# Expert stage: the top-k search of the next unit split into three parts and spread over the gather groups of the current unit, on VectorE

A Trainium2 kernel in raw Bass, reviewed for correctness before it was run.

## The reference

~~~python
import jax
import jax.numpy as jnp
from jax import lax
import numpy as np
D_MODEL = 1024
BATCH = 1
SEQ = 1024
DEPTH = 1
DEC_BATCH = 8
DEC_SEQ = 4
PAST_LEN = 8192
PAGE_SIZE = 128
NORM_EPS = 1e-5
HEAD_DIM = 64
N_Q_HEADS = 8
N_KV_HEADS = 2
Q_PER_KV = N_Q_HEADS // N_KV_HEADS
ATTN_WIDTH = N_Q_HEADS * HEAD_DIM
KV_WIDTH = N_KV_HEADS * HEAD_DIM
WINDOW = 128
ATTN_BLOCK = WINDOW
ROT_DIM = HEAD_DIM // 4
ROPE_THETA = 500000.0
ATTN_SCALE = HEAD_DIM ** -0.5
RWKV_HEADS = 8
RWKV_HEAD_DIM = 64
RWKV_WIDTH = RWKV_HEADS * RWKV_HEAD_DIM
DECAY_LORA = 32
AAA_LORA = 32
GATE_LORA = 96
GN_EPS = 64e-5
RWKV_COLS = 3 * RWKV_WIDTH + DECAY_LORA + AAA_LORA + GATE_LORA
RWKV_SPLITS = (RWKV_WIDTH, 2 * RWKV_WIDTH, 3 * RWKV_WIDTH, 3 * RWKV_WIDTH + DECAY_LORA,
               3 * RWKV_WIDTH + DECAY_LORA + AAA_LORA)
OFF_Q = 0
OFF_K = OFF_Q + ATTN_WIDTH
OFF_V = OFF_K + KV_WIDTH
OFF_B = OFF_V + KV_WIDTH
OFF_GATE = OFF_B + RWKV_COLS
IN_WIDTH = OFF_GATE + 2 * D_MODEL
N_KEYS = 128
N_EXPERTS = N_KEYS * N_KEYS
PEER_HEADS = 8
PEER_TOPK = 16
D_KEY = 256
D_KEY_HALF = D_KEY // 2
PEER_BLOCK = 128
kernel_name = "hybrid_swa_rwkv7_peer_step"
def rms_norm(x, g):
    xf = x.astype(jnp.float32)
    y = xf * lax.rsqrt(jnp.mean(xf * xf, axis=-1, keepdims=True) + NORM_EPS)
    return (y * g.astype(jnp.float32)).astype(x.dtype)
def rope_partial(x, pos):
    half = ROT_DIM // 2
    inv_freq = ROPE_THETA ** (-jnp.arange(half, dtype=jnp.float32) / half)
    ang = pos.astype(jnp.float32)[:, None] * inv_freq[None, :]
    cos = jnp.cos(ang)[:, None, :]
    sin = jnp.sin(ang)[:, None, :]
    xf = x.astype(jnp.float32)
    x1, x2, rest = xf[..., :half], xf[..., half:ROT_DIM], xf[..., ROT_DIM:]
    out = jnp.concatenate([x1 * cos - x2 * sin, x2 * cos + x1 * sin, rest], axis=-1)
    return out.astype(x.dtype)
def sink_softmax(s, sinks, mask):
    s = jnp.where(mask, s, -jnp.inf)
    sink_col = jnp.broadcast_to(sinks.astype(jnp.float32)[:, :, None, None], s.shape[:-1] + (1,))
    p = jax.nn.softmax(jnp.concatenate([s, sink_col], axis=-1), axis=-1)
    return p[..., :-1]
def window_attn_prompt(q, k, v, sinks):
    b, t = q.shape[:2]
    nb = t // ATTN_BLOCK
    qb = q.reshape(b, nb, ATTN_BLOCK, N_KV_HEADS, Q_PER_KV, HEAD_DIM)
    def band(z):
        zb = z.reshape(b, nb, ATTN_BLOCK, N_KV_HEADS, HEAD_DIM)
        prev = jnp.pad(zb, ((0, 0), (1, 0), (0, 0), (0, 0), (0, 0)))[:, :-1]
        return jnp.concatenate([prev, zb], axis=2)
    kb, vb = band(k), band(v)
    s = jnp.einsum("bnqkgd,bnskd->bnkgqs", qb, kb).astype(jnp.float32) * ATTN_SCALE
    i = jnp.arange(ATTN_BLOCK)[:, None]
    j = jnp.arange(2 * ATTN_BLOCK)[None, :]
    diff = ATTN_BLOCK + i - j
    blk = jnp.arange(nb)[:, None, None]
    mask = (diff >= 0) & (diff < WINDOW) & ((blk > 0) | (j >= ATTN_BLOCK))
    p = sink_softmax(s, sinks, mask[:, None, None])
    o = jnp.einsum("bnkgqs,bnskd->bnqkgd", p.astype(vb.dtype), vb)
    return o.reshape(b, t, ATTN_WIDTH)
def window_attn_sample(q, k, v, cache_k, cache_v, sinks):
    b, t = q.shape[:2]
    n_past = cache_k.shape[1]
    keys = jnp.concatenate([cache_k.astype(k.dtype), k], axis=1)
    vals = jnp.concatenate([cache_v.astype(v.dtype), v], axis=1)
    s = jnp.einsum("bqkgd,bskd->bkgqs", q, keys).astype(jnp.float32) * ATTN_SCALE
    i = jnp.arange(t)[:, None]
    j = jnp.arange(n_past + t)[None, :]
    diff = n_past + i - j
    mask = (diff >= 0) & (diff < WINDOW)
    p = sink_softmax(s, sinks, mask)
    o = jnp.einsum("bkgqs,bskd->bqkgd", p.astype(vals.dtype), vals).reshape(b, t, ATTN_WIDTH)
    return o, keys[:, t:], vals[:, t:]
def _wkv_step(S, inp):
    r, w, k, v, kk, bb = inp
    sa = jnp.einsum("bhij,bhj->bhi", S, kk)
    S = S * w[:, :, None, :] - sa[..., None] * bb[:, :, None, :] + v[..., None] * k[:, :, None, :]
    return S, jnp.einsum("bhij,bhj->bhi", S, r)
def rwkv7_time_mix(p, wkv0, shift0, lp):
    f32 = jnp.float32
    b, t, _ = p.shape
    prev = jnp.concatenate([shift0[:, None].astype(p.dtype), p[:, :-1]], axis=1)
    xm = p + lp["shift_mu"] * (prev - p)
    r, k, v, wl, al, gl = jnp.split(xm, RWKV_SPLITS, axis=-1)
    w_log = -jax.nn.softplus(-(lp["w0"] + jnp.tanh(wl) @ lp["w2"]).astype(f32)) - 0.5
    a = jax.nn.sigmoid((lp["a0"] + al @ lp["a2"]).astype(f32))
    g = jax.nn.sigmoid(gl) @ lp["g2"]
    def heads(z):
        return z.astype(f32).reshape(z.shape[:-1] + (RWKV_HEADS, RWKV_HEAD_DIM))
    r, k, v, a = heads(r), heads(k), heads(v), heads(a)
    decay = heads(jnp.exp(-jnp.exp(w_log)))
    kk = k * heads(lp["k_k"])
    kk = kk * lax.rsqrt(jnp.maximum(jnp.sum(kk * kk, axis=-1, keepdims=True), 1e-24))
    k = k * (1.0 + (a - 1.0) * heads(lp["k_a"]))
    xs = tuple(jnp.moveaxis(z, 1, 0) for z in (r, decay, k, v, kk, kk * a))
    wkv_t, y = lax.scan(_wkv_step, wkv0.astype(f32), xs)
    y = jnp.moveaxis(y, 0, 1)
    mean = jnp.mean(y, axis=-1, keepdims=True)
    var = jnp.mean(jnp.square(y - mean), axis=-1, keepdims=True)
    y = (y - mean) * lax.rsqrt(var + GN_EPS) * heads(lp["ln_x_w"]) + heads(lp["ln_x_b"])
    y = y + jnp.sum(r * k * lp["r_k"].astype(f32), axis=-1, keepdims=True) * v
    y = y.reshape(b, t, RWKV_WIDTH) * g.astype(f32)
    return y.astype(p.dtype), wkv_t, p[:, -1]
def peer_ffn(x, w_query, sub_keys, expert_u, expert_v):
    m = x.shape[0]
    pad = (-m) % PEER_BLOCK
    xb = jnp.pad(x, ((0, pad), (0, 0))).reshape(-1, PEER_BLOCK, D_MODEL)
    n_cand = PEER_TOPK * PEER_TOPK
    def block(xt):
        q = (xt @ w_query).reshape(PEER_BLOCK, PEER_HEADS, 2, D_KEY_HALF)
        s = jnp.einsum("thcd,hcnd->thcn", q, sub_keys).astype(jnp.float32)
        sv, si = lax.top_k(s, PEER_TOPK)
        cand_s = (sv[:, :, 0, :, None] + sv[:, :, 1, None, :]).reshape(PEER_BLOCK, PEER_HEADS, n_cand)
        cand_i = (si[:, :, 0, :, None] * N_KEYS + si[:, :, 1, None, :]).reshape(PEER_BLOCK, PEER_HEADS, n_cand)
        best_s, best_pos = lax.top_k(cand_s, PEER_TOPK)
        idx = jnp.take_along_axis(cand_i, best_pos, axis=-1)
        gate = jax.nn.softmax(best_s, axis=-1)
        u = expert_u[idx]
        v = expert_v[idx]
        act = jax.nn.gelu(jnp.einsum("thkd,td->thk", u, xt).astype(jnp.float32), approximate=False)
        return jnp.einsum("thk,thkd->td", (gate * act).astype(v.dtype), v)
    y = lax.map(block, xb)
    return y.reshape(-1, D_MODEL)[:m].astype(x.dtype)
def hybrid_layer(x, pos, lp, win_k, win_v, wkv0, shift0):
    b, t, _ = x.shape
    h = rms_norm(x, lp["norm1_g"])
    proj = h @ lp["w_in"] + lp["b_in"]
    q = rope_partial(proj[..., OFF_Q:OFF_K].reshape(b, t, N_Q_HEADS, HEAD_DIM), pos)
    k = rope_partial(proj[..., OFF_K:OFF_V].reshape(b, t, N_KV_HEADS, HEAD_DIM), pos)
    v = proj[..., OFF_V:OFF_B].reshape(b, t, N_KV_HEADS, HEAD_DIM)
    q = q.reshape(b, t, N_KV_HEADS, Q_PER_KV, HEAD_DIM)
    sinks = lp["attn_sinks"].reshape(N_KV_HEADS, Q_PER_KV)
    if win_k is None:
        att = window_attn_prompt(q, k, v, sinks)
        keep = min(WINDOW, t)
        new_k, new_v = k[:, t - keep:], v[:, t - keep:]
    else:
        att, new_k, new_v = window_attn_sample(q, k, v, win_k, win_v, sinks)
    rw, wkv_t, shift_t = rwkv7_time_mix(proj[..., OFF_B:OFF_GATE], wkv0, shift0, lp)
    gate_a = jax.nn.sigmoid(proj[..., OFF_GATE:OFF_GATE + D_MODEL])
    gate_b = jax.nn.sigmoid(proj[..., OFF_GATE + D_MODEL:])
    merged = gate_a * (att @ lp["w_up_a"]) + gate_b * (rw @ lp["w_up_b"])
    x = x + merged @ lp["w_o"]
    h2 = rms_norm(x, lp["norm2_g"]).reshape(b * t, D_MODEL)
    x = x + peer_ffn(h2, lp["w_query"], lp["sub_keys"], lp["expert_u"], lp["expert_v"]).reshape(b, t, D_MODEL)
    return x, new_k.astype(x.dtype), new_v.astype(x.dtype), wkv_t.astype(x.dtype), shift_t
def setup_inputs(seed: int = 0) -> dict:
    key = jax.random.key(seed)
    ks = iter(jax.random.split(key, 32))
    f32 = jnp.float32
    def nrm(shape, scale):
        return jax.random.normal(next(ks), shape, f32) * scale
    L = DEPTH
    win = min(WINDOW, PAST_LEN)
    return {
        "x_prompt": nrm((BATCH, SEQ, D_MODEL), 1.0),
        "x_sample": nrm((DEC_BATCH, DEC_SEQ, D_MODEL), 1.0),
        "cache_win_k": nrm((L, DEC_BATCH, win, N_KV_HEADS, HEAD_DIM), 1.0),
        "cache_win_v": nrm((L, DEC_BATCH, win, N_KV_HEADS, HEAD_DIM), 1.0),
        "state_wkv": nrm((L, DEC_BATCH, RWKV_HEADS, RWKV_HEAD_DIM, RWKV_HEAD_DIM), 0.3),
        "state_shift": nrm((L, DEC_BATCH, RWKV_COLS), 1.0),
        "norm1_g": 1.0 + nrm((L, D_MODEL), 0.05),
        "w_in": nrm((L, D_MODEL, IN_WIDTH), D_MODEL ** -0.5),
        "b_in": nrm((L, IN_WIDTH), 0.02),
        "attn_sinks": nrm((L, N_Q_HEADS), 0.5),
        "shift_mu": jax.random.uniform(next(ks), (L, RWKV_COLS), f32),
        "w0": nrm((L, RWKV_WIDTH), 0.5) - 0.5,
        "w2": nrm((L, DECAY_LORA, RWKV_WIDTH), 0.1 * DECAY_LORA ** -0.5),
        "a0": nrm((L, RWKV_WIDTH), 0.3),
        "a2": nrm((L, AAA_LORA, RWKV_WIDTH), 0.1 * AAA_LORA ** -0.5),
        "g2": nrm((L, GATE_LORA, RWKV_WIDTH), GATE_LORA ** -0.5),
        "k_k": 0.85 + nrm((L, RWKV_WIDTH), 0.05),
        "k_a": 1.0 + nrm((L, RWKV_WIDTH), 0.05),
        "r_k": nrm((L, RWKV_HEADS, RWKV_HEAD_DIM), 0.1),
        "ln_x_w": 1.0 + nrm((L, RWKV_WIDTH), 0.05),
        "ln_x_b": nrm((L, RWKV_WIDTH), 0.02),
        "w_up_a": nrm((L, ATTN_WIDTH, D_MODEL), ATTN_WIDTH ** -0.5),
        "w_up_b": nrm((L, RWKV_WIDTH, D_MODEL), RWKV_WIDTH ** -0.5),
        "w_o": nrm((L, D_MODEL, D_MODEL), D_MODEL ** -0.5),
        "norm2_g": 1.0 + nrm((L, D_MODEL), 0.05),
        "w_query": nrm((L, D_MODEL, PEER_HEADS * D_KEY), D_MODEL ** -0.5),
        "sub_keys": nrm((L, PEER_HEADS, 2, N_KEYS, D_KEY_HALF), D_KEY_HALF ** -0.5),
        "expert_u": nrm((L, N_EXPERTS, D_MODEL), D_MODEL ** -0.5),
        "expert_v": nrm((L, N_EXPERTS, D_MODEL), (PEER_HEADS * PEER_TOPK) ** -0.5),
        "final_norm_g": 1.0 + nrm((D_MODEL,), 0.05),
    }
def reference(x_prompt, x_sample, cache_win_k, cache_win_v, state_wkv, state_shift, norm1_g, w_in, b_in,
              attn_sinks, shift_mu, w0, w2, a0, a2, g2, k_k, k_a, r_k, ln_x_w, ln_x_b, w_up_a, w_up_b, w_o,
              norm2_g, w_query, sub_keys, expert_u, expert_v, final_norm_g):
    pos_p = jnp.arange(x_prompt.shape[1])
    pos_s = PAST_LEN + jnp.arange(x_sample.shape[1])
    hp, hs = x_prompt, x_sample
    pk, pv, pw, psh, sk, sv, sw, ssh = [], [], [], [], [], [], [], []
    for l in range(DEPTH):
        lp = dict(norm1_g=norm1_g[l], w_in=w_in[l], b_in=b_in[l], attn_sinks=attn_sinks[l],
                  shift_mu=shift_mu[l], w0=w0[l], w2=w2[l], a0=a0[l], a2=a2[l], g2=g2[l], k_k=k_k[l],
                  k_a=k_a[l], r_k=r_k[l], ln_x_w=ln_x_w[l], ln_x_b=ln_x_b[l], w_up_a=w_up_a[l],
                  w_up_b=w_up_b[l], w_o=w_o[l], norm2_g=norm2_g[l], w_query=w_query[l],
                  sub_keys=sub_keys[l], expert_u=expert_u[l], expert_v=expert_v[l])
        wkv0 = jnp.zeros((x_prompt.shape[0], RWKV_HEADS, RWKV_HEAD_DIM, RWKV_HEAD_DIM), jnp.float32)
        shift0 = jnp.zeros((x_prompt.shape[0], RWKV_COLS), x_prompt.dtype)
        hp, k_, v_, w_, s_ = hybrid_layer(hp, pos_p, lp, None, None, wkv0, shift0)
        pk.append(k_)
        pv.append(v_)
        pw.append(w_)
        psh.append(s_)
        hs, k_, v_, w_, s_ = hybrid_layer(hs, pos_s, lp, cache_win_k[l], cache_win_v[l], state_wkv[l],
                                          state_shift[l])
        sk.append(k_)
        sv.append(v_)
        sw.append(w_)
        ssh.append(s_)
    y_prompt = rms_norm(hp, final_norm_g)
    y_sample = rms_norm(hs, final_norm_g)
    prompt_win_k = jnp.stack(pk)
    prompt_win_v = jnp.stack(pv)
    prompt_wkv = jnp.stack(pw)
    prompt_shift = jnp.stack(psh)
    sample_win_k = jnp.stack(sk)
    sample_win_v = jnp.stack(sv)
    sample_wkv = jnp.stack(sw)
    sample_shift = jnp.stack(ssh)
    return (y_prompt, y_sample, prompt_win_k, prompt_win_v, prompt_wkv, prompt_shift, sample_win_k, sample_win_v, sample_wkv, sample_shift)
_drawn_inputs = setup_inputs
def setup_inputs(seed=0):
    import zlib
    import numpy as np
    out = dict(_drawn_inputs(seed))
    spreads = {}
    factors = {'attn_sinks': 8.0,
     'w2': 4.709,
     'k_k': 4.762,
     'ln_x_w': 3.909,
     'ln_x_b': 8.0,
     'norm2_g': 5.527}
    for name, (base, spread) in spreads.items():
        noise = np.random.default_rng([zlib.crc32(name.encode()), seed]).standard_normal(out[name].shape)
        drawn = base * np.exp(spread * noise) if base else spread * noise
        out[name] = jnp.asarray(drawn.astype(out[name].dtype))
    for name, factor in factors.items():
        out[name] = (out[name] * factor).astype(out[name].dtype)
    return out
~~~

## The kernel before

This version passed the check below.

Parts that the change does not touch are left out, as marked.

~~~python
from contextlib import ExitStack, contextmanager
import numpy as np
import concourse.bass as bass
from concourse import mybir
ALU = mybir.AluOpType
ACT = mybir.ActivationFunctionType
AX = mybir.AxisListType
F32 = mybir.dt.float32
U32 = mybir.dt.uint32
ds = bass.ds
P = 128
D = 1024
KT = D // P
TP = 1024
NB, NS = 8, 4
TS = NB * NS
T = TP + TS
TT = (T + P - 1) // P
NC = 3
CW = T // NC
HD = 64
NQ, NKV = 8, 2
QW, KW = NQ * HD, NKV * HD
QKV = QW + 2 * KW
ROT = HD // 4
RH = ROT // 2
WIN = 128
NBLK = TP // WIN
RW = 512
NPAIR = RW // P
LW, LA, LG = 32, 32, 96
NMAIN = 3 * RW // P
OFF_B = QKV
OFF_G = OFF_B + 3 * RW + LW + LA + LG
CH = 64
LANES = 4
NQUAD = TP // CH // LANES
LEVELS = 6
PH, NKEY, TOPK = 8, 128, 16
NHALF = 2 * PH
NSLOT = PH * TOPK
WORK = (25 + LEVELS - 1) * LANES * P + 2 * LANES + 6 * P
NEG = -1.0e30
EPS = 1e-5
GN_EPS = 64e-5
SCALE = HD ** -0.5
def tokens_in(tile):
    return P if tile < TP // P else TS
class Chain:
    def __init__(self, eng, sem, base=0):
        self.eng, self.sem, self.base, self.n = eng, sem, base, 0
# ... lines 52 to 69 left out
class Program:
# ... lines 71 to 73 left out
    def sb(self, ctx, name, shape, dt=F32):
        return ctx.enter_context(self.nc.sbuf_tensor(name, shape, dt))
    def ps(self, ctx, name, shape, dt=F32):
        return ctx.enter_context(self.nc.psum_tensor(name, shape, dt))
    def sems(self, *names):
        new = [self.held.enter_context(self.nc.semaphore(n)) for n in names]
# ... lines 80 to 95 left out
    def build(self, until=99):
        nc = self.nc
        dr = lambda n, s: nc.dram_tensor(n, s, F32).ap()
# ... lines 99 to 184 left out
    def project_rwkv(self):
        nc, i, o = self.nc, self.i, self.o
        hT = self.hT
        with self.stage() as (c, block):
# ... lines 189 to 207 left out
            LORAS = [(0, LW, self.lw), (LW, LA, self.la), (LW + LA, LG, self.lg)]
            MIX = 6
            LASTS = 2
# ... lines 211 to 294 left out
            def _(e):
# ... lines 296 to 299 left out
                with e.Fori(0, NMAIN // 2) as t:
                    for s in range(2):
                        ch = Chain(e, mstep, (2 * t + s) * 8)
                        ch(e.tensor_copy(mucol[:, s, :], mu[:, ds(2 * t + s, 1)]))
                        e.wait_ge(evac, NC * (2 * t + s + 2))
                        mix(e, ch, s, P, sh[:, ds(2 * t + s, 1), :].rearrange("p o b -> p (o b)"), mucol[:, s, :],
                            self.mixed[:, ds(2 * t + s, 1), :].rearrange("p o t -> p (o t)"),
                            last[:, ds(2 * t + s, 1), :].rearrange("p o b -> p (o b)"))
                        assert ch.n == 8
                        e.sem_inc(laststep, 1)
                ch = Chain(e, mstep, NMAIN * 8)
                for m, (off, width, out) in enumerate(LORAS):
                    e.wait_ge(evac, NC * (NMAIN + m + 2))
# ... lines 313 to 361 left out
    def rope(self):
        nc, i = self.nc, self.i
        NH = NQ + NKV
        with self.stage() as (c, block):
# ... lines 366 to 374 left out
            def _(e):
                e.wait_ge(tab_in, 32)
                ch = Chain(e, step)
                for rows, a, b in ((P, 0, TT - 1), (TS, TT - 1, TT)):
                    heads = self.qkv[0:rows, a:b, 0:NH * HD].rearrange("p m (h d) -> p m h d", h=NH)
# ... lines 380 to 392 left out
    def attention(self):
# ... lines 394 to 396 left out
        G = NQ // NKV
        with self.stage() as (c, block):
# ... lines 399 to 422 left out
            NP = 2 * G // 4
            VS = 8
            LAST = NBLK - 2
# ... lines 426 to 458 left out
            def _(e):
# ... lines 460 to 469 left out
                def block_of(u, s, last):
                    e.wait_ge(qk_c, 2 * (u + 1))
                    for g in range(NKV):
# ... lines 473 to 481 left out
                        mm.then_inc(s_done, 1)
                    if not last:
                        e.wait_ge(a_c, u + 1)
                        turn(u + 1, 1 - s)
# ... lines 486 to 507 left out
                    e.wait_ge(o_taken, 2 * (u + 1) + 1)
                    if not last:
                        e.wait_ge(qk_c, 2 * (u + 2))
                    for j in range(4):
# ... lines 512 to 521 left out
            def _(e):
# ... lines 523 to 526 left out
                def block_of(u, s, last):
                    for g in range(NKV):
# ... lines 529 to 533 left out
                        e.activation(es[:, g, :], sx[:, g, :], ACT.Exp).then_inc(expd, 1)
                        if g == 0 and not last:
                            turned(u + 1, 1 - s)
                        for n in range(NP):
# ... lines 538 to 546 left out
            def _(e):
                def masked(u, s, g, mask):
                    w = 2 * u + g
                    ch = Chain(e, vstep, VS * u * 2 + g * (VS - 3))
                    e.wait_ge(s_done, w + 1)
                    ch(e.scalar_tensor_tensor(out=sc[:, g], in0=pss[:], scalar=SCALE,
# ... lines 553 to 564 left out
                def weighted(u, s, g):
                    w = 2 * u + g
                    ch = Chain(e, vstep, VS * u * 2 + 2 * (VS - 3) + 3 * g)
                    e.wait_ge(expd, (G + 1) * (w + 1))
                    ch(e.tensor_tensor(den[:, g, :], den[:, g, :], es[:, g, :], ALU.add))
# ... lines 570 to 596 left out
    def attention_decode(self):
        nc, i = self.nc, self.i
        qkv, attT, ident = self.qkv, self.attT, self.ident
        G = NQ // NKV
        NKC = NB * WIN
        with self.stage() as (c, block):
# ... lines 603 to 697 left out
            def _(e):
                for g in range(NKV):
                    ch = Chain(e, vst, 7 * g)
                    e.wait_ge(sdone, g + 1)
                    e.wait_ge(ptt, 3 * g)
# ... lines 703 to 763 left out
    def rwkv_elementwise(self, j):
# ... lines 765 to 768 left out
        with self.stage() as (c, block):
# ... lines 770 to 817 left out
            def _(e):
                ch = Chain(e, va)
                e.wait_ge(par_in, 64)
                ch(e.tensor_scalar(omka[:], par[:, 3:4], -1.0, 1.0, ALU.mult, ALU.add))
# ... lines 822 to 866 left out
    def rwkv_chunks(self, j):
# ... lines 868 to 870 left out
        L = LANES
        H2 = L // 2
        with self.stage() as (c, block):
# ... lines 874 to 879 left out
            XY = [big(), big()]
# ... lines 881 to 897 left out
            NL = LEVELS - 1
            MASKED = 4
# ... lines 900 to 928 left out
            def _(e):
# ... lines 930 to 935 left out
                def step_out(q, l):
                    s, z = l % 2, q % 2
                    if l == 0 and q:
                        e.wait_ge(y_c, q)
                    e.wait_ge(nsa_v, L * q + l + 1)
# ... lines 941 to 946 left out
                def prepare(q, steps):
# ... lines 948 to 961 left out
                    for n, m in enumerate((ab, bb, kb, vb)):
                        if n >= 2:
                            e.wait_ge(t_c, 4 * q + n - 1)
                        if n == 2 and steps:
                            step_out(q - 1, 0)
                        for l in range(L):
                            mm = e.transpose(b[4 + n % 2][:, l, :], m[:, l, :], ident[:])
                        mm.then_inc(tposed, 1)
                    for n in range(NL):
# ... lines 971 to 973 left out
                        for h in range(2):
# ... lines 975 to 978 left out
                            mm.then_inc(p_d[h], 1)
                        if steps and n + 1 < L:
                            step_sa(q - 1, n + 1)
                        for h in range(2):
# ... lines 983 to 988 left out
                            mm.then_inc(xy_d[h], 1)
                        if steps and n + 1 < L:
                            step_out(q - 1, n + 1)
                    e.wait_ge(t_c, 4 * (q + 1))
# ... lines 993 to 1010 left out
            def _(e):
# ... lines 1012 to 1020 left out
                def prepare(q, steps):
# ... lines 1022 to 1028 left out
                    for n in range(NL):
                        for h in range(2):
                            e.wait_ge(p_d[h], NL * q + n + 1)
                            e.copy(Pm[h][:], b_p[h][:, 0:H2, :]).then_inc(p_c[h], 1)
                        if steps and n + 1 < L:
                            step_decay(q - 1, n + 1)
                        if steps and n + 1 == L:
                            outputs(q - 1)
                    e.wait_ge(r1_d, q + 1)
# ... lines 1038 to 1048 left out
            def _(e):
# ... lines 1050 to 1059 left out
                def prepare(q, steps):
                    ch = Chain(e, g_v, MASKED * q)
                    e.wait_ge(gram, 2 * q + 1)
                    for h in range(2):
# ... lines 1064 to 1080 left out
                    ch(e.tensor_tensor(brk[q % 2][:], b[3][:].rearrange("p l (a w) -> p l a w", a=2),
                                       self.upto[:].unsqueeze(1).to_broadcast([P, L, 2, CH]), ALU.mult))
                    assert ch.n == MASKED
                    if steps:
                        step_state(q - 1, 0)
                    for n in range(NL):
                        if steps and n + 1 < L:
                            step_sa(q - 1, n + 1)
                        for h in range(2):
                            e.wait_ge(xy_d[h], NL * q + n + 1)
                            part = slice(0 if n + 1 < NL else H2, L)
                            e.tensor_tensor(XY[h][:, part, :], XY[h][:, part, :], b_xy[h][:, part, :], ALU.subtract
                                            ).then_inc(xy_v[h], 1)
                        if steps and n + 1 < L:
                            step_state(q - 1, n + 1)
                e.memset(st[:, 0, :], 0.0).then_inc(st_v, 1)
# ... lines 1097 to 1110 left out
    def rwkv_decode(self):
        nc, i, o = self.nc, self.i, self.o
        ident, dv = self.ident, self.dv
        L, Q = NPAIR, 2 * TS
        with self.stage() as (c, block):
# ... lines 1116 to 1252 left out
            def _(e):
                m = lambda k: mk[:, k, :].unsqueeze(1).to_broadcast([Q, L, Q])
                eye = ident[0:Q, 0:Q].unsqueeze(1).to_broadcast([Q, L, Q])
                e.wait_ge(d_in, 64)
                ch = Chain(e, g_v)
                e.wait_ge(gram, 1)
                ch(e.tensor_tensor(Y[:], q4(b[0], Q, Q), m(1), ALU.mult))
# ... lines 1260 to 1286 left out
    def rwkv_out(self):
        nc, i = self.nc, self.i
        with self.stage() as (c, block):
# ... lines 1290 to 1299 left out
            V = 5
# ... lines 1301 to 1331 left out
            def _(e):
                e.memset(epsc[:], GN_EPS).then_inc(eps_set, 1)
                e.wait_ge(par_in, 16)
                for j in range(NPAIR):
                    ch = Chain(e, vst, V * j)
                    y = self.mixed[:, 2 * NPAIR + j, :]
                    s = j % 2
# ... lines 1339 to 1352 left out
                    ch.settle()
                    assert ch.n == V
    def merge(self):
        nc, i = self.nc, self.i
        rwT, outT = self.mixed[:, 0:NPAIR, :], self.mixed[:, NPAIR:NPAIR + KT, :]
        NW = 2 * KT + 2 * NPAIR
# ... lines 1359 to 1540 left out
            pscore = self.ps(c, "ps_score", [P, NC, 512])
            q_d, q_c, s_d, s_c = self.sems("q_done", "q_copied", "s_done2", "s_copied")
            w_in, sk_in, s_out = (self.sems(n + "0", n + "1") for n in ("wq2_in", "sk_in", "s_out"))
            @block.sync
            def _(e):
                with e.Fori(0, PH) as h:
                    for z in range(2):
                        u = 2 * h + z
                        e.wait_ge(s_d, u)
                        e.dma_start(w[:, z, :, :], i["w_query"][ds(u, 1)].rearrange("o p k f -> (o p) k f")
                                    ).then_inc(w_in[z], 16)
                        e.dma_start(sk[:, z, :], i["sub_keys"][ds(u, 1)].rearrange("o p f -> (o p) f")
                                    ).then_inc(sk_in[z], 16)
            @block.tensor
            def _(e):
                e.sem_inc(s_d, 1)
                with e.Fori(0, PH) as h:
                    for z in range(2):
                        u = 2 * h + z
                        e.wait_ge(w_in[z], 16 * (h + 1))
                        e.wait_ge(q_c, u)
                        for k in range(KT):
                            for n in range(NC):
                                mm = e.matmul(pq[:, n, 0:CW], w[:, z, k, :], self.hT[:, k, n * CW:(n + 1) * CW],
                                              start=(k == 0), stop=(k == KT - 1))
                        mm.then_inc(q_d, 1)
                        e.wait_ge(q_c, u + 1)
                        e.wait_ge(sk_in[z], 16 * (h + 1))
                        e.wait_ge(s_c, 2 * u)
                        for m in range(TT):
                            n = tokens_in(m)
                            mm = e.matmul(pscore[0:n, m // 4, (m % 4) * P:(m % 4 + 1) * P], q[:, z, m * P:m * P + n],
                                          sk[:, z, :], start=True, stop=True)
                        mm.then_inc(s_d, 1)
            @block.scalar
            def _(e):
                with e.Fori(0, PH) as h:
                    for z in range(2):
                        u = 2 * h + z
                        e.wait_ge(q_d, u + 1)
                        e.wait_ge(s_d, u)
                        e.copy(q[:, z, :].rearrange("p (n w) -> p n w", n=NC), pq[:, :, 0:CW]).then_inc(q_c, 1)
            @block.vector
            def _(e):
                with e.Fori(0, PH) as h:
                    for z in range(2):
                        u = 2 * h + z
                        e.wait_ge(s_d, u + 2)
                        e.wait_ge(s_out[z], 32 * h)
                        e.tensor_copy(so[:, z, 0:8, :].rearrange("p (a b) k -> p a (b k)", a=2), pscore[:, 0:2, :]
                                      ).then_inc(s_c, 1)
                        e.tensor_copy(so[0:TS, z, 8, :], pscore[0:TS, 2, 0:P]).then_inc(s_c, 1)
            @block.gpsimd
            def _(e):
                with e.Fori(0, PH) as h:
                    for z in range(2):
                        u = 2 * h + z
                        e.wait_ge(s_c, 2 * (u + 1))
                        cols = slice(z * NKEY, (z + 1) * NKEY)
                        e.dma_start(self.s_d[0:TP * PH // P, :, cols].rearrange("(m h) p k -> h p m k", h=PH)[ds(h, 1)]
                                    .rearrange("o p m k -> (o p) m k"), so[:, z, 0:TT - 1, :]).then_inc(s_out[z], 16)
                        e.dma_start(self.s_d[TP * PH // P:, :, cols].rearrange("u (q p) k -> (u q) p k", p=TS)[ds(h, 1)]
                                    .rearrange("o p k -> (o p) k"), so[0:TS, z, TT - 1, :]).then_inc(s_out[z], 16)
                for z in range(2):
                    e.wait_ge(s_out[z], 32 * PH)
    def experts(self):
        nc, i, o = self.nc, self.i, self.o
        RING, G = TOPK // 2, 4
        NG = TOPK // G
        PT = TP // P
        HU = P // TS
        DU = PH // HU
        NU = PT * PH + DU
        with self.stage() as (c, block):
            ring = self.sb(c, "ring", [P, RING, 2 * D])
            hrow = self.sb(c, "h2_tile", [P, D])
            hnext = self.sb(c, "h2_next", [P, D])
            xrow = self.sb(c, "x1_tile", [P, D])
            grow = self.sb(c, "gf_row", [P, D])
            epsc = self.sb(c, "eps3", [P, 1])
            fold = self.sb(c, "fold", [P, TS])
            sc = self.sb(c, "s_unit", [P, 2, 2, NKEY])
            sm = self.sb(c, "s_left", [P, 2, NKEY])
            sv = self.sb(c, "top_s", [P, 2, TOPK])
            si = self.sb(c, "top_i", [P, 2, TOPK], U32)
            sif = self.sb(c, "top_if", [P, 2, TOPK])
            cand = self.sb(c, "cand", [P, TOPK * TOPK])
            cleft = self.sb(c, "cand_left", [P, TOPK * TOPK])
            bs = self.sb(c, "best_s", [P, TOPK])
            bp = self.sb(c, "best_pos", [P, TOPK], U32)
            ranks = self.sb(c, "ranks", [P, 2, TOPK], U32)
            ranksf = self.sb(c, "ranks_f", [P, 2, TOPK])
            iota = self.sb(c, "iota", [P, TOPK])
            hot = self.sb(c, "hot", [P, 2, TOPK, TOPK])
            pick = self.sb(c, "pick", [P, 2, TOPK])
            idx = self.sb(c, "expert_id", [P, 2, TOPK], U32)
            nmax = self.sb(c, "neg_max", [P, 1])
            ex = self.sb(c, "exp_s", [P, 2, TOPK])
            den = self.sb(c, "gate_den", [P, 2, 1])
            gate = self.sb(c, "gate", [P, 2, TOPK])
            dot = self.sb(c, "dots", [P, 2, TOPK])
            act = self.sb(c, "acts", [P, 2, TOPK])
            wt = self.sb(c, "weights", [P, 2, TOPK])
            diag = self.sb(c, "diag", [P, 2 * G, P])
            zero = self.sb(c, "zero", [P, P])
            x2 = self.sb(c, "x2", [P, D])
            sq = self.sb(c, "sq3", [P, D])
            col = self.sb(c, "col3", [P, 2])
            yrow = self.sb(c, "y_tile", [P, D])
            acc = self.ps(c, "acc", [P, 2, 512])
            (passed, c_in, const_set, found, idx_d, exp_d, gate_d, dots, gelu, wtd, diagd, pv, accd, x2d, ssd, rootd,
             norm_d, yd, y_out) = self.sems(
                "passed", "c3_in", "const3_set", "topk", "idx_done", "exp_done", "gate_done", "dots_done", "gelu_done",
                "wt_done", "diag_done", "v_used", "acc_done", "x2_done", "ss3", "root3", "norm3", "y_done", "y_out")
            s_in = self.sems("su_in0", "su_in1")
            h_in, x_in, h_c = self.sems("hr_in", "x1r_in", "h2_copied")
            uv_in = self.sems(*[f"uv_in{n}" for n in range(RING)])
            FOUND = 26
            @block.sync
            def _(e):
                e.dma_start(grow[:], i["final_g"].to_broadcast([P, D])).then_inc(c_in, 16)
                e.dma_start(iota[:], i["iota"].to_broadcast([P, TOPK])).then_inc(c_in, 16)
                e.dma_start(fold[:], i["fold"]).then_inc(c_in, 16)
                def unit_scores(u, z):
                    e.dma_start(sc[:, z, :, :], self.s_d[ds(u, 1)].rearrange("o p (z k) -> (o p) z k", z=2)
                                ).then_inc(s_in[z], 16)
                def tile_rows(m, first):
                    decode = isinstance(m, int) and m == PT
                    for n in range(HU):
                        row = first + (0 if decode else n * TS)
                        e.dma_start(hnext[n * TS:(n + 1) * TS, :], self.h2_d[ds(row, TS), :]).then_inc(h_in, 16)
                    n = TS if decode else P
                    return lambda: e.dma_start(xrow[0:n, :], self.x1_d[ds(first, n), :]).then_inc(x_in, 16)
                def tile(m, units, next_first):
                    e.wait_ge(h_c, m + 1)
                    x_rows = tile_rows(m + 1, next_first)
                    e.wait_ge(pv, TOPK * (PH * m + 1) + 1)
                    x_rows()
                    with e.Fori(0, units // 2) as hh:
                        for z in range(2):
                            u = m * PH + 2 * hh + z
                            e.wait_ge(idx_d, u)
                            unit_scores(u + 1, 1 - z)
                unit_scores(0, 0)
                tile_rows(0, 0)()
                with e.Fori(0, PT - 1) as m:
                    tile(m, PH, (m + 1) * P)
                tile(PT - 1, PH, TP)
                for u in range(PT * PH, NU - 1):
                    e.wait_ge(idx_d, u)
                    unit_scores(u + 1, (u + 1) % 2)
            @block.gpsimd
            def _(e):
                with e.Fori(0, NU // 2) as t:
                    for z in range(2):
                        u = 2 * t + z
                        e.wait_ge(idx_d, u + 1)
                        for k in range(TOPK):
                            e.wait_ge(pv, TOPK * u + k + TOPK - RING + 1)
                            e.sem_inc(passed, 1)
                            e.indirect_dma_start(out=ring[:, k % RING, :], out_offset=None, in_=i["uv"],
                                                 in_offset=bass.IndirectOffsetOnAxis(ap=idx[:, z, k:k + 1], axis=0)
                                                 ).then_inc(uv_in[k % RING], 16)
            @block.vector
            def _(e):
                e.memset(epsc[:], EPS).then_inc(const_set, 1)
                e.memset(zero[:], 0.0).then_inc(const_set, 1)
                def find(u, z, loaded):
                    ch = Chain(e, found, FOUND * u)
                    e.wait_ge(s_in[z], 16 * loaded)
                    e.sem_inc(passed, 1)
                    for half in range(2):
                        ch(e.max(out=sv[:, half, 0:8], in_=sc[:, z, half, :]))
                    ch.settle()
                    e.sem_inc(passed, 1)
                    for half in range(2):
                        ch(e.max_index(out=si[:, half, 0:8], in_max=sv[:, half, 0:8], in_values=sc[:, z, half, :]))
                        ch(e.match_replace(out=sm[:, half, :], in_to_replace=sv[:, half, 0:8],
                                           in_values=sc[:, z, half, :], imm_value=-3.0e38))
                    ch.settle()
                    e.sem_inc(passed, 1)
                    for half in range(2):
                        ch(e.max(out=sv[:, half, 8:16], in_=sm[:, half, :]))
                    ch.settle()
                    e.sem_inc(passed, 1)
                    for half in range(2):
                        ch(e.max_index(out=si[:, half, 8:16], in_max=sv[:, half, 8:16], in_values=sm[:, half, :]))
                    ch(e.tensor_tensor(cand[:].rearrange("p (a b) -> p a b", a=TOPK),
                                       sv[:, 0, :].unsqueeze(2).to_broadcast([P, TOPK, TOPK]),
                                       sv[:, 1, :].unsqueeze(1).to_broadcast([P, TOPK, TOPK]), ALU.add))
                    ch.settle()
                    ch(e.tensor_copy(sif[:], si[:]))
                    ch(e.max(out=bs[:, 0:8], in_=cand[:]))
                    ch.settle()
                    ch(e.tensor_scalar(nmax[:], bs[:, 0:1], -1.0, None, ALU.mult))
                    ch(e.max_index(out=bp[:, 0:8], in_max=bs[:, 0:8], in_values=cand[:]))
                    ch(e.match_replace(out=cleft[:], in_to_replace=bs[:, 0:8], in_values=cand[:], imm_value=-3.0e38))
                    ch.settle()
                    e.sem_inc(passed, 1)
                    ch(e.max(out=bs[:, 8:16], in_=cleft[:]))
                    ch.settle()
                    e.sem_inc(passed, 1)
                    ch(e.max_index(out=bp[:, 8:16], in_max=bs[:, 8:16], in_values=cleft[:]))
                    ch.settle()
                    ch(e.tensor_scalar(ranks[:, 0, :], bp[:], 4, None, ALU.logical_shift_right))
                    ch(e.tensor_scalar(ranks[:, 1, :], bp[:], 15, None, ALU.bitwise_and))
                    ch.settle()
                    ch(e.tensor_copy(ranksf[:], ranks[:]))
                    ch.settle()
                    for half in range(2):
                        ch(e.tensor_tensor(hot[:, half], ranksf[:, half, :].unsqueeze(2).to_broadcast([P, TOPK, TOPK]),
                                           iota[:].unsqueeze(1).to_broadcast([P, TOPK, TOPK]), ALU.is_equal))
                    ch.settle()
                    ch(e.tensor_tensor(hot[:], hot[:], sif[:].unsqueeze(2).to_broadcast([P, 2, TOPK, TOPK]), ALU.mult))
                    ch.settle()
                    ch(e.tensor_reduce(pick[:], hot[:], AX.X, ALU.add))
                    ch.settle()
                    ch(e.scalar_tensor_tensor(out=idx[:, z, :], in0=pick[:, 0, :], scalar=float(NKEY),
                                              in1=pick[:, 1, :], op0=ALU.mult, op1=ALU.add))
                    assert ch.n == FOUND, ch.n
                    ch.settle()
                    e.sem_inc(idx_d, 1)
                def unit(u, z, loaded, rows=None, norm=None):
                    e.wait_ge(exp_d, u + 1)
                    e.reciprocal(den[:, z, :], den[:, z, :]).then_inc(gate_d, 1)
                    e.wait_ge(gate_d, 2 * u + 1)
                    e.tensor_scalar(gate[:, z, :], ex[:, z, :], den[:, z, :], None, ALU.mult).then_inc(gate_d, 1)
                    if rows is not None:
                        e.wait_ge(h_c, rows)
                    for g in range(NG):
                        for k in range(G * g, G * (g + 1)):
                            e.wait_ge(uv_in[k % RING], 16 * (TOPK // RING * u + k // RING + 1))
                            mm = e.tensor_tensor_reduce(ring[:, k % RING, 0:D], ring[:, k % RING, 0:D], hrow[:], 1.0, 0.0,
                                                        ALU.mult, ALU.add, dot[:, z, k:k + 1])
                        mm.then_inc(dots, 1)
                        if g == 0 and norm is not None:
                            last_norm(norm, P)
                        if g == 1 and loaded is not None:
                            find(u + 1, 1 - z, loaded)
                        e.wait_ge(gelu, NG * u + g + 1)
                        ks = slice(G * g, G * (g + 1))
                        e.tensor_tensor(wt[:, z, ks], act[:, z, ks], gate[:, z, ks], ALU.mult).then_inc(wtd, 1)
                def last_norm(m, n):
                    e.wait_ge(rootd, m + 1)
                    e.reciprocal(col[0:n, 1:2], col[0:n, 1:2]).then_inc(norm_d, 1)
                    e.wait_ge(norm_d, m + 1)
                    e.wait_ge(y_out, 16 * m)
                    e.scalar_tensor_tensor(out=yrow[0:n, :], in0=x2[0:n, :], scalar=col[0:n, 1:2], in1=grow[0:n, :],
                                           op0=ALU.mult, op1=ALU.mult).then_inc(yd, 1)
                e.wait_ge(c_in, 48)
                find(0, 0, 1)
                unit(0, 0, 1, rows=1)
                with e.Fori(0, PT) as m:
                    t = m * (PH // 2)
                    unit(2 * t + 1, 1, t + 2)
                    with e.Fori(1, PH // 2) as hh:
                        unit(2 * (t + hh), 0, t + hh + 1)
                        unit(2 * (t + hh) + 1, 1, t + hh + 2)
                    unit(2 * (t + PH // 2), 0, t + PH // 2 + 1, rows=m + 2, norm=m)
                for u in range(PT * PH + 1, NU):
                    unit(u, u % 2, (u + 1) // 2 + 1 if u + 1 < NU else None)
                last_norm(PT, TS)
            @block.scalar
            def _(e):
                e.wait_ge(const_set, 2)
                e.wait_ge(c_in, 48)
                def exps(u, z):
                    e.wait_ge(idx_d, u + 1)
                    e.activation(ex[:, z, :], bs[:], ACT.Exp, bias=nmax[:], accum_out=den[:, z, :]).then_inc(exp_d, 1)
                def unit(u, z, places, last=False):
                    n = P if places is self.ident else TS
                    for g in range(NG):
                        ks = slice(G * g, G * (g + 1))
                        e.wait_ge(dots, NG * u + g + 1)
                        e.activation(act[:, z, ks], dot[:, z, ks], ACT.Gelu).then_inc(gelu, 1)
                        e.wait_ge(wtd, NG * u + g + 1)
                        for k in range(G * g, G * (g + 1)):
                            e.wait_ge(pv, TOPK * u + k + TOPK - 2 * G + 1)
                            e.mul(diag[:, k % (2 * G), 0:n], places[:], wt[:, z, k:k + 1]).then_inc(diagd, 1)
                    if not last:
                        exps(u + 1, 1 - z)
                def root_mean_square(m, n):
                    e.wait_ge(accd, m + 1)
                    e.wait_ge(yd, m)
                    e.copy(x2[0:n, :], acc[0:n, :, :].rearrange("p a b -> p (a b)")).then_inc(x2d, 1)
                    e.wait_ge(x2d, m + 1)
                    e.activation(sq[0:n, :], x2[0:n, :], ACT.Square, accum_out=col[0:n, 0:1]).then_inc(ssd, 1)
                    e.wait_ge(ssd, m + 1)
                    e.activation(col[0:n, 1:2], col[0:n, 0:1], ACT.Sqrt, bias=epsc[0:n], scale=1.0 / D
                                 ).then_inc(rootd, 1)
                def copy_rows(m):
                    e.wait_ge(h_in, 16 * HU * (m + 1))
                    e.copy(hrow[:], hnext[:]).then_inc(h_c, 1)
                def store(m, n, row):
                    e.wait_ge(yd, m + 1)
                    e.dma_start(o["y"][ds(row, n), :], yrow[0:n, :]).then_inc(y_out, 16)
                exps(0, 0)
                copy_rows(0)
                with e.Fori(0, PT) as m:
                    with e.Fori(0, PH // 2) as hh:
                        for z in range(2):
                            unit(m * PH + 2 * hh + z, z, self.ident)
                    copy_rows(m + 1)
                    root_mean_square(m, P)
                    store(m, P, m * P)
                for u in range(PT * PH, NU):
                    unit(u, u % 2, fold, u == NU - 1)
                root_mean_square(PT, TS)
                store(PT, TS, TP)
                e.wait_ge(y_out, 16 * (PT + 1))
            @block.tensor
            def _(e):
                def begin(m, n):
                    e.wait_ge(x_in, 16 * (m + 1))
                    e.wait_ge(x2d, m)
                    for d in range(2):
                        e.matmul(acc[0:n, d, :], self.ident[0:n, 0:n], xrow[0:n, d * 512:(d + 1) * 512],
                                 start=True, stop=False)
                def unit(u, n):
                    for k in range(TOPK):
                        e.wait_ge(diagd, TOPK * u + k + 1)
                        for d in range(2):
                            mm = e.matmul(acc[0:n, d, :], diag[:, k % (2 * G), 0:n],
                                          ring[:, k % RING, D + d * 512:D + (d + 1) * 512], start=False, stop=False)
                        mm.then_inc(pv, 1)
                def end(n):
                    for d in range(2):
                        mm = e.matmul(acc[0:n, d, :], zero[0:n, 0:n], grow[0:n, d * 512:(d + 1) * 512],
                                      start=False, stop=True)
                    mm.then_inc(accd, 1)
                e.wait_ge(const_set, 2)
                e.wait_ge(c_in, 48)
                e.sem_inc(pv, TOPK)
                with e.Fori(0, PT) as m:
                    begin(m, P)
                    with e.Fori(0, PH) as h:
                        unit(m * PH + h, P)
                    end(P)
                begin(PT, TS)
                for u in range(PT * PH, NU):
                    unit(u, TS)
                end(TS)
def layout(inp):
    a = {k: np.ascontiguousarray(v) for k, v in inp.items()}
    f = np.float32
    eye = np.eye(P, dtype=f)
    head = np.kron(np.eye(2, dtype=f), np.ones((HD, HD), f))
    x = np.concatenate([a["x_prompt"].reshape(TP, D), a["x_sample"].reshape(TS, D)])
    w_in = a["w_in"][0]
    main = slice(OFF_B, OFF_B + 3 * RW)
    lora = slice(OFF_B + 3 * RW, OFF_G)
    tiles = lambda v: v.reshape(-1, P).T
    def loras(v):
        v = np.moveaxis(v, -1, 0)
        out = np.zeros((LG, 3) + v.shape[1:], f)
        for m, (off, n) in enumerate(((0, LW), (LW, LA), (LW + LA, LG))):
            out[:n, m] = v[off:off + n]
        return out
    pos = np.concatenate([np.arange(TP), np.tile(8192 + np.arange(NS), NB)]).astype(f)
    pos = np.concatenate([pos, np.zeros(TT * P - T, f)])
    angle = pos[:, None] * (f(500000.0) ** (-np.arange(RH, dtype=f) / f(RH)))[None, :]
    rope = [fn(angle).astype(f).reshape(TT, P, RH).transpose(1, 0, 2) for fn in (np.cos, np.sin)]
    diff = WIN + np.arange(WIN)[:, None] - np.arange(2 * WIN)[None, :]
    seen = (diff >= 0) & (diff < WIN)
    band = np.where(seen, f(0), f(NEG))
    first = np.where(seen & (np.arange(2 * WIN) >= WIN)[None, :], f(0), f(NEG))
    row_b, row_n = (np.tile(z, NQ // NKV)[:, None] for z in (np.repeat(np.arange(NB), NS), np.tile(np.arange(NS), NB)))
    key_b = np.concatenate([np.repeat(np.arange(NB), WIN), np.repeat(np.arange(NB), NS)])[None, :]
    key_j = np.concatenate([np.tile(np.arange(WIN), NB), WIN + np.tile(np.arange(NS), NB)])[None, :]
    ddiff = WIN + row_n - key_j
    dmask = np.where((row_b == key_b) & (ddiff >= 0) & (ddiff < WIN), f(0), f(NEG))
    ct = np.tile(np.arange(CH), 2)
# ... lines 1913 to 1917 left out
    db, dn = np.tile(np.repeat(np.arange(NB), NS), 2), np.tile(np.arange(NS), 2 * NB)
# ... lines 1919 to 1930 left out
    return {
# ... lines 1932 to 1961 left out
        "fold": np.tile(np.eye(TS, dtype=f), (P // TS, 1)),
# ... lines 1963 to 1965 left out
OUTS = {"y": (T, D), "prompt_win_k": (WIN, KW), "prompt_win_v": (WIN, KW), "prompt_wkv": (NQ, HD, HD),
        "shift": (1 + NB, OFF_G - OFF_B), "sample_win_k": (NB, WIN, KW), "sample_win_v": (NB, WIN, KW),
        "sample_wkv": (NB, NQ, HD, HD)}
def kernel(**inputs):
# ... lines 1970 to 1973 left out
    for name, array in layout(inputs).items():
        array = np.ascontiguousarray(array)
        arrays[f"in_{name}_dram"] = array
        ins[name] = nc.dram_tensor(f"in_{name}_dram", array.shape, mybir.dt.from_np(array.dtype),
                                   kind="ExternalInput").ap()
    for name, shape in OUTS.items():
        outs[name] = nc.dram_tensor(f"out_{name}_dram", shape, F32, kind="ExternalOutput").ap()
# ... lines 1981 to 1989 left out
~~~

## The change

The search that picks the next unit's experts used to run as one long block on VectorE in the middle of a unit. The change cuts it into a key search, a pair search and an id computation, and runs one part after each of the first three groups. Each part comes after the group's weights are written, so ScalarE and TensorE can start on the weighted expert rows sooner and the search overlaps their work. The step counts `KEYS`, `PAIRS` and `FOUND` keep the one `found` semaphore running through the three parts.

~~~diff
--- before.py
+++ after.py
@@ -1654,9 +1654,9 @@
                 "wt_done", "diag_done", "v_used", "acc_done", "x2_done", "ss3", "root3", "norm3", "y_done", "y_out")
             s_in = self.sems("su_in0", "su_in1")
             h_in, x_in, h_c = self.sems("hr_in", "x1r_in", "h2_copied")
             uv_in = self.sems(*[f"uv_in{n}" for n in range(RING)])
-            FOUND = 26
+            KEYS, PAIRS, FOUND = 11, 7, 26
             @block.sync
             def _(e):
                 e.dma_start(grow[:], i["final_g"].to_broadcast([P, D])).then_inc(c_in, 16)
                 e.dma_start(iota[:], i["iota"].to_broadcast([P, TOPK])).then_inc(c_in, 16)
@@ -1704,9 +1704,9 @@
             @block.vector
             def _(e):
                 e.memset(epsc[:], EPS).then_inc(const_set, 1)
                 e.memset(zero[:], 0.0).then_inc(const_set, 1)
-                def find(u, z, loaded):
+                def find_keys(u, z, loaded):
                     ch = Chain(e, found, FOUND * u)
                     e.wait_ge(s_in[z], 16 * loaded)
                     e.sem_inc(passed, 1)
                     for half in range(2):
@@ -1727,8 +1727,11 @@
                         ch(e.max_index(out=si[:, half, 8:16], in_max=sv[:, half, 8:16], in_values=sm[:, half, :]))
                     ch(e.tensor_tensor(cand[:].rearrange("p (a b) -> p a b", a=TOPK),
                                        sv[:, 0, :].unsqueeze(2).to_broadcast([P, TOPK, TOPK]),
                                        sv[:, 1, :].unsqueeze(1).to_broadcast([P, TOPK, TOPK]), ALU.add))
+                    assert ch.n == KEYS
+                def find_pairs(u):
+                    ch = Chain(e, found, FOUND * u + KEYS)
                     ch.settle()
                     ch(e.tensor_copy(sif[:], si[:]))
                     ch(e.max(out=bs[:, 0:8], in_=cand[:]))
                     ch.settle()
@@ -1740,8 +1743,11 @@
                     ch(e.max(out=bs[:, 8:16], in_=cleft[:]))
                     ch.settle()
                     e.sem_inc(passed, 1)
                     ch(e.max_index(out=bp[:, 8:16], in_max=bs[:, 8:16], in_values=cleft[:]))
+                    assert ch.n == PAIRS
+                def find_ids(u, z):
+                    ch = Chain(e, found, FOUND * u + KEYS + PAIRS)
                     ch.settle()
                     ch(e.tensor_scalar(ranks[:, 0, :], bp[:], 4, None, ALU.logical_shift_right))
                     ch(e.tensor_scalar(ranks[:, 1, :], bp[:], 15, None, ALU.bitwise_and))
                     ch.settle()
@@ -1756,9 +1762,9 @@
                     ch(e.tensor_reduce(pick[:], hot[:], AX.X, ALU.add))
                     ch.settle()
                     ch(e.scalar_tensor_tensor(out=idx[:, z, :], in0=pick[:, 0, :], scalar=float(NKEY),
                                               in1=pick[:, 1, :], op0=ALU.mult, op1=ALU.add))
-                    assert ch.n == FOUND, ch.n
+                    assert KEYS + PAIRS + ch.n == FOUND
                     ch.settle()
                     e.sem_inc(idx_d, 1)
                 def unit(u, z, loaded, rows=None, norm=None):
                     e.wait_ge(exp_d, u + 1)
@@ -1772,24 +1778,31 @@
                             e.wait_ge(uv_in[k % RING], 16 * (TOPK // RING * u + k // RING + 1))
                             mm = e.tensor_tensor_reduce(ring[:, k % RING, 0:D], ring[:, k % RING, 0:D], hrow[:], 1.0, 0.0,
                                                         ALU.mult, ALU.add, dot[:, z, k:k + 1])
                         mm.then_inc(dots, 1)
-                        if g == 0 and norm is not None:
-                            last_norm(norm, P)
-                        if g == 1 and loaded is not None:
-                            find(u + 1, 1 - z, loaded)
                         e.wait_ge(gelu, NG * u + g + 1)
                         ks = slice(G * g, G * (g + 1))
                         e.tensor_tensor(wt[:, z, ks], act[:, z, ks], gate[:, z, ks], ALU.mult).then_inc(wtd, 1)
+                        if g == 0 and norm is not None:
+                            last_norm(norm, P)
+                        if loaded is not None:
+                            if g == 0:
+                                find_keys(u + 1, 1 - z, loaded)
+                            if g == 1:
+                                find_pairs(u + 1)
+                            if g == 2:
+                                find_ids(u + 1, 1 - z)
                 def last_norm(m, n):
                     e.wait_ge(rootd, m + 1)
                     e.reciprocal(col[0:n, 1:2], col[0:n, 1:2]).then_inc(norm_d, 1)
                     e.wait_ge(norm_d, m + 1)
                     e.wait_ge(y_out, 16 * m)
                     e.scalar_tensor_tensor(out=yrow[0:n, :], in0=x2[0:n, :], scalar=col[0:n, 1:2], in1=grow[0:n, :],
                                            op0=ALU.mult, op1=ALU.mult).then_inc(yd, 1)
                 e.wait_ge(c_in, 48)
-                find(0, 0, 1)
+                find_keys(0, 0, 1)
+                find_pairs(0)
+                find_ids(0, 0)
                 unit(0, 0, 1, rows=1)
                 with e.Fori(0, PT) as m:
                     t = m * (PH // 2)
                     unit(2 * t + 1, 1, t + 2)
~~~

## The check

The check is the build for the chip, then a run in the instruction-level simulator with its race detector on. The run must end, and the outputs must be finite and agree with the reference within bounds. The ways it can end:

A. it passes
B. a data race: two accesses to the same memory (SBUF, PSUM or DRAM) that nothing orders, a PSUM bank conflict among them
C. a semaphore race: a wait that different increments can meet, or an increment or clear that is not ordered with a wait and can change what the wait sees
D. deadlock or hang: instructions wait on each other for ever, whether the build finds the cycle, the simulator stops, or the run times out
E. NaN or inf turns up in an output or on the way
F. wrong values: finite, but they differ from the reference by more than the check allows
G. a read of memory that was never written or still holds another tile's data, or an access out of bounds
H. the build refuses the kernel: no space, an operand or instruction that the hardware rules do not allow, or a check of the builder such as low-precision accumulation
I. the chip stops the program with an error

## The review, before the run

**Handshake between VectorE and ScalarE at a tile boundary: least trusted.**

In the new `unit`, everything extra comes after `e.wait_ge(gelu, NG * u + g + 1)` and the write of `wt`. That includes `last_norm(norm, P)`. Previously `last_norm` ran after `mm.then_inc(dots, 1)` and before the `gelu` wait.

ScalarE's loop body for tile `m` is eight units, then `copy_rows(m + 1)`, `root_mean_square(m, P)` and `store(m, P, m * P)`. `store` begins with `e.wait_ge(yd, m + 1)`, a blocking wait in ScalarE's own in-order stream. The only increment of `yd` is the last instruction of `last_norm` on VectorE.

With m = 0:
- Units 0 to 7 give 32 `gelu` increments, four per unit. ScalarE runs `exps(8)` at the end of unit 7, so `exp_d` reaches 9.
- ScalarE then runs `copy_rows(1)`, so `h_c` is 2, and `root_mean_square(0)`, so `rootd` is 1. It stops at `yd >= 1`.
- VectorE enters unit 8 with `rows=2, norm=0`. The waits on `exp_d >= 9` and `h_c >= 2` pass. Expert rows 0 to 3 are reduced and `dots` becomes 33.
- VectorE now waits for `gelu >= NG * 8 + 0 + 1 = 33`. The 33rd `gelu` belongs to ScalarE's unit 8, which lies behind `store(0)`.
- `last_norm(0)`, which would raise `yd`, lies behind VectorE's `gelu` wait.

VectorE waits for ScalarE and ScalarE waits for VectorE. No other engine raises `yd` or `gelu`. TensorE then stops for lack of `diagd`, and GpSimd stops once the ring is full. In the old order `last_norm` raised `yd` before VectorE waited on `gelu`, so the cycle did not exist. Nothing in this depends on data or timing.

**Step counts of the search.** `find_keys` issues 2 + 4 + 2 + 2 + 1 = 11 steps. `find_pairs` issues 2 + 3 + 1 + 1 = 7. `find_ids` issues 2 + 1 + 2 + 1 + 1 + 1 = 8. The sum is 26, so the asserts hold. Each later part starts with `ch.settle()` on a base that includes the earlier parts' steps. The body of `Chain` is not shown, but other stages already start chains at a middle base.

**`bs` and `nmax`.** ScalarE's `exps(u)` reads them. `find_pairs(u + 1)` rewrites them inside `unit(u)`, which began with `e.wait_ge(exp_d, u + 1)`. Safe.

**`sv`, `si`, `cand`, `sm`, `hot`, `pick`.** Only VectorE touches them. `find_ids` settles before it raises `idx_d`, so the next `find_keys` starts after all earlier readers have finished. Safe.

**`sc` slots.** `unit_scores(u + 1, 1 - z)` waits for `idx_d >= u`, which means the search of unit u − 1 has finished with that slot. The `loaded` counts are unchanged. Safe.

**`idx` slots.** `find_ids(u + 1, 1 - z)` rewrites the slot of unit u − 1. All of that unit's gathers landed before VectorE left unit u − 1, through the `uv_in` waits. Safe.

**Ring and later `idx_d`.** `idx_d` for u + 1 is now raised after group 2 of unit u. The gathers of unit u do not need it. ScalarE's `exps(u + 1)` comes after group 3, so inside a tile there is no cycle. Unit 0 and units 1 to 7 run through.

**`wt`, `act`, `gate`, `dot`.** These are double slots on z with the same waits as before. The arithmetic is unchanged.

**Shapes, dtypes, space.** No tile or PSUM bank was added, and the operands are the same. The build has nothing new to refuse.

The split of the search is sound. The relocation of `last_norm` behind the `gelu` wait stops the run at the first tile boundary, before the first `y` row is stored.

Chances: A 2%, B 1%, C 1%, D 94%, E 0%, F 1%, G 0%, H 1%, I 0%.

Forecast: D

## The result

The version deadlocked.

~~~text
DeadlockException: Deadlock detected!
simulate(): machine quiescent with 14 timeline(s) still parked — deadlock:
  core 0 I-5541: parked on SemWait { wait: SyncWait { sync_type: semaphore, id: 132, ant_name: Some("v_used"), wait_mode: sem_ge_reg, wait_value: None, wait_reg: Some("SP_tmp_5538") }, receive_overhead_ns: 0 }
  core 0 I-5680: parked on SemWait { wait: SyncWait { sync_type: semaphore, id: 132, ant_name: Some("v_used"), wait_mode: sem_ge_reg, wait_value: None, wait_reg: Some("Pool_tmp_5677") }, receive_overhead_ns: 8 }
  core 0 I-6496: parked on SemWait { wait: SyncWait { sync_type: semaphore, id: 135, ant_name: Some("gelu_done"), wait_mode: sem_ge_reg, wait_value: None, wait_reg: Some("DVE_tmp_6493") }, receive_overhead_ns: 7 }
  core 0 I-6498: parked on DeviceAcquire { device: Engine { engine: DVE, component: WAIT_STAGE }, role: OTHER, parts: DeviceParts { mask: 65535, mode: 0 } }
  core 0 I-7048: parked on DeviceAcquire { device: Engine { engine: PE, component: WAIT_STAGE }, role: OTHER, parts: DeviceParts { mask: 65535, mode: 0 } }
  core 0 I-7048: parked on SemWait { wait: SyncWait { sync_type: semaphore, id: 133, ant_name: Some("diag_done"), wait_mode: sem_ge_reg, wait_value: None, wait_reg: Some("PE_tmp_7045") }, receive_overhead_ns: 29 }
  core 0 I-7049: parked on DeviceAcquire { device: Engine { engine: PE, component: WAIT_STAGE }, role: OTHER, parts: DeviceParts { mask: 65535, mode: 0 } }
  core 0 I-7051: parked on DeviceAcquire { device: Engine { engine: PE, component: WAIT_STAGE }, role: OTHER, parts: DeviceParts { mask: 65535, mode: 0 } }
  core 0 I-7427: parked on SemWait { wait: SyncWait { sync_type: semaphore, id: 158, ant_name: Some("y_done"), wait_mode: sem_ge_reg, wait_value: None, wait_reg: Some("Activation_tmp_6897") }, receive_overhead_ns: 4 }
  Core 0: ACT waits for DVE, DVE waits for ACT.
  The program has branches, so an instruction said to be still to come may never run.
  Core 0: ACT is stuck at I-7427 (FusedRegOps, just before kernel.py:1849): y_done (Sem158) is 0 and must be >= 1. DVE I-6505 (TensorScalarPtr, kernel.py:1799) would add 1, but comes 4 instructions after I-6496, where DVE is stuck; 1 more instruction would add to it.
  Core 0: DVE is stuck at I-6496 (TensorTensor, kernel.py:1784): gelu_done (Sem135) is 32 and must be >= 33. ACT I-6708 (Activation, kernel.py:1828) adds 1 on each pass of its loop, and ACT is stuck in that loop at I-7427; 15 more instructions would add to it.
[cut]
~~~

## The repair

A later version passed the same check. Against the failing version:

~~~diff
--- before.py
+++ after.py
@@ -1773,23 +1773,23 @@
                     e.tensor_scalar(gate[:, z, :], ex[:, z, :], den[:, z, :], None, ALU.mult).then_inc(gate_d, 1)
                     if rows is not None:
                         e.wait_ge(h_c, rows)
                     for g in range(NG):
                         for k in range(G * g, G * (g + 1)):
                             e.wait_ge(uv_in[k % RING], 16 * (TOPK // RING * u + k // RING + 1))
                             mm = e.tensor_tensor_reduce(ring[:, k % RING, 0:D], ring[:, k % RING, 0:D], hrow[:], 1.0, 0.0,
                                                         ALU.mult, ALU.add, dot[:, z, k:k + 1])
                         mm.then_inc(dots, 1)
+                        if g == 0 and norm is not None:
+                            last_norm(norm, P)
                         e.wait_ge(gelu, NG * u + g + 1)
                         ks = slice(G * g, G * (g + 1))
                         e.tensor_tensor(wt[:, z, ks], act[:, z, ks], gate[:, z, ks], ALU.mult).then_inc(wtd, 1)
-                        if g == 0 and norm is not None:
-                            last_norm(norm, P)
                         if loaded is not None:
                             if g == 0:
                                 find_keys(u + 1, 1 - z, loaded)
                             if g == 1:
                                 find_pairs(u + 1)
                             if g == 2:
                                 find_ids(u + 1, 1 - z)
                 def last_norm(m, n):
                     e.wait_ge(rootd, m + 1)
~~~

## Which parts matter

Each of these was run through the same check:

- only the part of the repair at lines 1782 to 1782 (from `e.wait_ge(gelu, NG * u + g + 1)`) of the failing version: failed with a data race ("RaceCondition: Single-core race (core 0) / READ(col3) without proper synchronization with prior op WRITE(col3) which is DVE instruction #1566, but this READ is only synchronized with DVE instructions through #1564. / Prior Instruction I-6507 : DVE Reciprocal wait:S[root3]>=R[DVE_tmp_6491] out=[dt.float32@col3_set+1:[[2, 128], [1, 1]]] in=[dt.float32@col3_set+1:[[2, 128], [1, 1]]]  update:S[norm3]++1")
- only the part of the repair at lines 1785 to 1786 (from `if g == 0 and norm is not None:`) of the failing version: deadlocked, as before

## Why

**The cycle.** In the failing `unit` on VectorE, the code order for g = 0 is:
- `mm.then_inc(dots, 1)`
- `e.wait_ge(gelu, NG * u + g + 1)`
- the write of `wt`
- `last_norm(norm, P)`

The last instruction of `last_norm` is the `scalar_tensor_tensor` that ends in `.then_inc(yd, 1)`. The only other `yd` increment is in `last_norm(PT, TS)`, at the very end of the VectorE program.

On ScalarE the body for one tile runs eight units, then `copy_rows(m + 1)`, `root_mean_square(m, P)` and `store(m, P, m * P)`. `store` opens with `e.wait_ge(yd, m + 1)`. The next unit's `gelu` increments lie behind that wait.

**With m = 0.** Units 0 to 7 give 8 × 4 = 32 `gelu` increments. ScalarE finishes them, raises `h_c` and `rootd`, and stops at `yd >= 1`.

VectorE calls unit 8 with `rows=2, norm=0`. It reduces the first four expert rows and raises `dots` to 33. It then needs `gelu >= 4 * 8 + 0 + 1 = 33`. The 33rd increment is behind ScalarE's `store`. The first `yd` is behind VectorE's wait.

**The tool message agrees number for number.**
- `gelu_done (Sem135) is 32 and must be >= 33`, with VectorE held at I-6496, kernel.py:1784. That is the `wt` product that carries the wait.
- `y_done (Sem158) is 0 and must be >= 1`, with ScalarE held at I-7427.
- I-6505, which would raise `y_done`, `comes 4 instructions after I-6496`.

The other parked engines follow from these two. TensorE lacks `diag_done`. SyncE and GpSimd wait on `v_used`, which TensorE raises.

**What the repair does.** It puts `last_norm` back between `mm.then_inc(dots, 1)` and the `gelu` wait, and deletes the later call. VectorE then raises `yd` before it asks for the new unit's `gelu`. What `last_norm` itself needs, `rootd >= m + 1` and `y_out >= 16 * m`, ScalarE supplies before or at earlier stores. The cycle is gone, so this is a cure.

**What the part runs decide.**
- Only the inserted call failed with a race instead of a deadlock. `last_norm` then runs twice for one tile.
  - The first call already raises `norm_d` to m + 1 at m = 0, so in the second call `e.wait_ge(norm_d, m + 1)` no longer proves that the second `reciprocal` has written `col`.
  - That fits `WRITE(col3)` by a `Reciprocal` at I-6507, with the later read ordered only through an earlier VectorE instruction.
  - By code order the second call lies past the `gelu` wait, so the insertion is what breaks the cycle.
- Only the deletion still deadlocked. Inside the tile loop nothing then raises `yd` at all.

So the insertion breaks the cycle, and the deletion is needed to keep one call per tile.

**What has nothing to do with it.** The repair keeps the split into `find_keys`, `find_pairs` and `find_ids`, the counts `KEYS, PAIRS, FOUND = 11, 7, 26`, and the place of the three parts after the `wt` write. That version passed.

**Not settled.** The race message is cut before the reading instruction is named, so the `scalar_tensor_tensor` of the second call as the reader comes from the code. Other places for `last_norm` ahead of the `gelu` wait were not run.

## On a chip

It would hang on a chip too. The Trainium skill's architecture page says that engines run their own instruction streams and synchronise only through semaphores, and its page "Debugging Trainium Hangs" names unsatisfiable semaphore waits as a cause of hangs; the two waits in the code do not depend on timing or data. No chip run is shown.

## The review in hindsight

The review named the cause and the letter. The deciding step was to write out ScalarE's order past the eight units and set it against VectorE's: "The 33rd `gelu` belongs to ScalarE's unit 8, which lies behind `store(0)`", and "`last_norm(0)`, which would raise `yd`, lies behind VectorE's `gelu` wait." The tool printed the same values, 32 against 33 and 0 against 1.

It also noticed that `last_norm` had moved along with the search, although the search was the visible subject of the change. Its closing of the search buffers and step counts is borne out by the later version, which keeps them and passes.

One small gap: it listed TensorE and GpSimd as stopping afterwards but left out SyncE, which the tool shows parked on `v_used`.

## What to carry to other kernels

When work is moved behind a wait, list every semaphore that the moved work raises and find who waits for it. If the engine that answers the crossed wait must first pass a wait that needs one of those increments, the two engines hold each other. Look especially at loop boundaries, where one engine's in-order stream runs its tile-end work before it starts the next unit. When a call is moved, also check that the old one is gone: a second call can meet a counting wait with the first call's increment, as the race in the part run fits.
